# A change to a kernel

A Trainium2 kernel in Tile. Each change is traced through the code before it is run; then its result is given, and at the end why.

## The inputs

From the reference program:

~~~python
D_MODEL = 1024
BATCH = 1
SEQ = 256
DEPTH = 2
CTX_LEN = 256
GRID_W = 64
EPS = 1e-6
F32 = jnp.float32
HY_WIDTH = D_MODEL // 2
HY_ORDER = 2
HY_IN = (HY_ORDER + 1) * HY_WIDTH
HY_SHORT = 3
HY_BANDS = 16
HY_EMB = 2 * HY_BANDS + 1
HY_HIDDEN = 64
HY_DECAY_SLOW = -math.log(1e-2) / 1.5
HY_DECAY_FAST = -math.log(1e-2) / 0.3
HEAD_DIM = 64
N_Q_HEADS = (D_MODEL // 2) // HEAD_DIM
N_KV_HEADS = N_Q_HEADS // 4
Q_PER_KV = N_Q_HEADS // N_KV_HEADS
ATTN_WIDTH = N_Q_HEADS * HEAD_DIM
KV_WIDTH = N_KV_HEADS * HEAD_DIM
IN_EVEN = HY_IN + ATTN_WIDTH + 2 * KV_WIDTH
MIX_EVEN = HY_WIDTH + ATTN_WIDTH
ROPE_THETA = 10000.0
Q_BLOCK = 128
D_FF = 256 * ((8 * D_MODEL // 3 + 255) // 256)
S5_WIDTH = D_MODEL
S5_GROUP = 16
S5_GROUPS = S5_WIDTH // S5_GROUP
S5_STATE = 64
S5_DT_MIN = 1e-3
S5_DT_MAX = 1e-1
N_EXPERTS = 8
TOP_K = 2
D_FF_EXPERT = 7 * D_MODEL // 2
N_EVEN = (DEPTH + 1) // 2
N_ODD = DEPTH // 2
kernel_name = 'hybrid_hyena_gqa_s5_moe_dit'
~~~

The reference program's inputs, by name, type and shape:

~~~text
x: float32 [1, 256, 1024]
c: float32 [1, 1024]
ctx: float32 [1, 256, 1024]
c_ctx: float32 [1024]
ada_w: float32 [2, 1024, 6144]
ada_b: float32 [2, 6144]
norm_mix_pre: float32 [2, 1024]
norm_mix_post: float32 [2, 1024]
norm_ffn_pre: float32 [2, 1024]
norm_ffn_post: float32 [2, 1024]
ev_w_in: float32 [1, 1024, 2304]
ev_hy_conv_w: float32 [1, 3, 1536]
ev_hy_conv_b: float32 [1, 1536]
ev_hy_f_w1: float32 [1, 33, 64]
ev_hy_f_b1: float32 [1, 64]
ev_hy_f_w2: float32 [1, 64, 64]
ev_hy_f_b2: float32 [1, 64]
ev_hy_f_wout: float32 [1, 64, 2048]
ev_hy_freq: float32 [1, 64]
ev_hy_skip: float32 [1, 2, 512]
ev_q_norm: float32 [1, 64]
ev_k_norm: float32 [1, 64]
ev_w_out: float32 [1, 1024, 1024]
ev_ffn_w_gate: float32 [1, 1024, 2816]
ev_ffn_w_up: float32 [1, 1024, 2816]
ev_ffn_w_down: float32 [1, 2816, 1024]
od_w_in: float32 [1, 1024, 1024]
od_s5_lambda_re: float32 [1, 2, 64, 64]
od_s5_lambda_im: float32 [1, 2, 64, 64]
od_s5_log_step: float32 [1, 2, 64]
od_s5_b_re: float32 [1, 2, 64, 64, 16]
od_s5_b_im: float32 [1, 2, 64, 64, 16]
od_s5_c_re: float32 [1, 2, 64, 16, 64]
od_s5_c_im: float32 [1, 2, 64, 16, 64]
od_s5_d: float32 [1, 1024]
od_glu_w_a: float32 [1, 1024, 1024]
od_glu_w_b: float32 [1, 1024, 1024]
od_router: float32 [1, 1024, 8]
od_moe_w_gate: float32 [1, 8, 1024, 3584]
od_moe_w_up: float32 [1, 8, 1024, 3584]
od_moe_w_down: float32 [1, 8, 3584, 1024]
~~~

## The kernel

This version passes the check below. Parts that the changes do not touch are left out, as marked.

~~~python
import math
from contextlib import ExitStack
import numpy as np
import concourse.bass as bass
import concourse.tile as tile
from concourse import mybir
F32 = mybir.dt.float32
F32R = mybir.dt.float32r
BF16 = mybir.dt.bfloat16
I32 = mybir.dt.int32
AF = mybir.ActivationFunctionType
OP = mybir.AluOpType
AX = mybir.AxisListType
PSUM = bass.MemoryType.PSUM
P = 128
D = 1024
KD = D // P
TOK = 512
EPS = 1e-6
FF = 2816
NFT = FF // P
NE = 8
FFE = 3584
def build(tc, A, out, stages=("s0", "mix0", "ffn0", "mix1", "moe"), dbg=None):
    nc = tc.nc
    V, S, G, T, SY = nc.vector, nc.scalar, nc.gpsimd, nc.tensor, nc.sync
    dbg = dbg or {}
    es = ExitStack()
    def open_pool(st, name, bufs=1, space=None, side=None):
        kw = {"reuse_waits": "tile"}
        if space is not None:
            kw["space"] = space
        if side is not None:
            kw["side"] = side
        return st.enter_context(tc.tile_pool(name=name, bufs=bufs, **kw))
# ... lines 36 to 41 left out
    W_ = {"first": []}
    def open_w(st, name, raw, hl):
        W_["p"] = open_pool(st, name, 1, side="right")
        W_["hl"] = hl
        W_["ring"] = [lambda: W_["p"].tile([P, 2048], F32, tag="w", name="w", bufs=raw)] * raw
    open_w(es, "wp", 4, 4)
    apool = open_pool(es, "ada", side="right")
    def bank(name, tag="b", n=None):
        return W_["ps"].tile([P, 512], F32, tag=tag, name=name, bufs=n or W_["n"])
    def fbank(name):
        return psf.tile([P, 512], F32, tag="f", name=name, bufs=1)
    def open_ps(st, name, n):
        W_["ps"] = open_pool(st, name, 1, PSUM)
        W_["n"] = n
    def dump(name, ap):
        if name in dbg:
            SY.dma_start(dbg[name], ap)
    fill = []
    def step(n=1, jobs=fill):
        while n > 0 and jobs:
            try:
                next(jobs[0])
                n -= 1
            except StopIteration:
                jobs.pop(0)
    def drain():
        step(1 << 30)
    cpk = cp.tile([P, 712], F32, name="cpk")
# ... lines 70 to 76 left out
    cnd = hp.tile([32, P], F32, tag="hH", name="cnd")
# ... lines 78 to 84 left out
    rows = hp.tile([P, P], F32, tag="hL", name="rows")
    V.memset(rows, 0.0)
    epsc = cp.tile([P, 1], F32, name="epsc")
    V.memset(epsc, EPS)
    S.activation(cnd[0:16], cnd[0:16], AF.Silu)
    scol = cp.tile([P, KD, 32], F32, name="scol")
# ... lines 91 to 94 left out
    fqc = cp.tile([P, 3], F32, name="fqc")
    V.tensor_copy(fqc, pc[:, 16:19])
    cols = cp.tile([P, P], F32, name="cols")
# ... lines 98 to 101 left out
    def prow(r, n, src, w=P):
        G.dma_start(rows[r:r + n, 0:w], src)
    def param_cols():
        pc = fbank("pc")
        T.transpose(pc[:, 0:P], rows, ident)
        V.tensor_copy(cols, pc[:, 0:P])
    def tok_src(t):
        a = A["ctx"] if t < 2 else A["x"]
        return a[0, (t % 2) * P:(t % 2 + 1) * P, :]
    def raw_tile():
        if W_["first"]:
            return W_["first"].pop(0)()
        W_["ring"].append(W_["ring"].pop(0))
        return W_["ring"][-1]()
    def more_raw(*tiles):
        W_["ring"][:0] = [lambda t=t: t for t in tiles]
    def kload(w2d, k0, c0, n):
        nk = 2048 // n
        w = raw_tile()
        SY.dma_start(w.rearrange("p (k c) -> p k c", k=nk),
                     w2d[k0 * P:(k0 + nk) * P, c0:c0 + n].rearrange("(k p) c -> p k c", p=P))
        return w
    def wsplit(w, n=2048, eng=None):
        hl = []
        for i in range(2):
            h = W_["p"].tile([P, 1024], F32R, tag="wh", name="wh", bufs=W_["hl"])
            l = W_["p"].tile([P, 1024], F32R, tag="wl", name="wl", bufs=W_["hl"])
# ... lines 129 to 133 left out
        def get(o, n):
            h, l = hl[o // 1024]
            o %= 1024
            return h[:, o:o + n], l[:, o:o + n]
        return get
    def mm3(b, aH, aL, bH, bL, start, stop):
        T.matmul(b, aH, bH, start=start, stop=False)
        T.matmul(b, aL, bH, start=False, stop=False)
        T.matmul(b, aH, bL, start=False, stop=stop)
    def sqrt_table(after):
        d = sm.tile([P, 1], F32, tag="sqt", name="sqt")
        S.activation(d, after, AF.Sqrt, scale=0.0, bias=epsc)
    def split_to(h, l, src, eng=None):
        S.activation(h, src, AF.Copy)
        (eng or V).tensor_tensor(l, src, h.bitcast(F32), op=OP.subtract)
    def rsqrt_(ss, n, inv_n, name):
        v = sm.tile([P, n], F32, tag="rv%d" % n, name="rv")
        y = sm.tile([P, n], F32, tag=name, name="ry")
        q = sm.tile([P, n], F32, tag="rq%d" % n, name="rq")
        S.activation(q, ss, AF.Sqrt, scale=inv_n, bias=epsc)
        V.tensor_scalar(v, ss, inv_n, EPS, OP.mult, OP.add)
        V.reciprocal(y, q)
        V.tensor_tensor(q, y, y, op=OP.mult)
        V.scalar_tensor_tensor(q, q, -0.5, v, OP.mult, OP.mult)
        V.scalar_tensor_tensor(y, q, 1.5, y, OP.add, OP.mult)
        return y
    adr = tc.dram_tile([2, 2, 6 * D], F32, name="adr")
    acol = {}
    def ada_pair(layer, p):
        rb = apool.tile([P, 512], F32, tag="adb", name="adb")
        ac = cp.tile([P, 16, 2], F32, tag="ac%d%d" % (layer, p), name="acol")
# ... lines 165 to 168 left out
        if p > 0:
            gb = apool.tile([P, 512], F32, tag="adg", name="adg")
# ... lines 171 to 175 left out
        b = psa.tile([P, 512], F32, tag="a", name="adp", bufs=1)
# ... lines 177 to 196 left out
    def row_load(tp, src, tag):
        r = tp.tile([P, D], F32, tag=tag, name="row")
        S.dma_start(r, src.to_broadcast([P, D]))
        return r
    def gate_rows(layer, chunk, tp, streams=(0, 1)):
        return [row_load(tp, adr[layer, s:s + 1, chunk * D:(chunk + 1) * D], "grow%d" % s) for s in streams]
    def mod_cols(layer, chunk, gain_col):
        def col(c):
            o = (c % 2) * KD
            return acol[layer, c // 2][:, o:o + KD, :]
        Gc = cp.tile([P, KD, 2], F32, tag="mg%d%d" % (layer, chunk), name="mg")
        V.scalar_tensor_tensor(Gc, col(chunk + 1), 1.0, gain_col.unsqueeze(2).to_broadcast([P, KD, 2]),
                               OP.add, OP.mult)
        return Gc, col(chunk)
    def h_tiles(pool):
        return [pool.tile([P, KD, TOK], F32R, tag=t_, name=t_) for t_ in ("hH", "hL")]
    def prenorm(t, x_, xs, mod, h2, tp, perm=False):
        hH, hL = h2
        s = t // 2
        ss = sm.tile([P, 1], F32, tag="pss", name="pss")
        sq = tp.tile([P, D], BF16, tag="sq", name="sq")
# ... lines 218 to 222 left out
        for kh in range(2):
            b = bank("ptr")
            ht = tp.tile([P, 4, P], F32, tag="ht", name="ht", bufs=2)
# ... lines 226 to 247 left out
    def prenorm_all(mod, h2, tp, perm=False):
        for t in range(4):
            x_ = tp.tile([P, D], F32, tag="xs", name="xs", bufs=2)
            S.dma_start(x_, tok_src(t) if cur[0] is None else xd[cur[0]][t])
            for _ in prenorm(t, x_, x_, lambda: mod, h2, tp, perm):
                pass
    def boundary(t, x_, b2, rowg, mod, h2, tp, perm=False, store=None):
        postnorm(x_, b2, rowg, tp)
        if store is not None:
            SY.dma_start(store, x_)
        yield
        xs = tp.tile([P, D], F32, tag="xs", name="xs", bufs=2)
        yield from prenorm(t, x_, xs, lambda: mod, h2, tp, perm)
    def token_major(hH, hL, W, c0, cb_=None):
        bs = [bank("tm") for _ in range(4)]
        for u in range(2):
            get = wsplit(kload(W, 4 * u, c0, 512))
            for t in range(4):
                for kk in range(4):
                    k = 4 * u + kk
                    mm3(bs[t], hH[:, k, t * P:(t + 1) * P], hL[:, k, t * P:(t + 1) * P],
                        *get(kk * 512, 512), k == 0, k == KD - 1)
                if cb_ is not None:
                    cb_()
        return bs
    xd = [tc.dram_tile([4, P, D], F32, name="xd%d" % i) for i in range(3)]
    cur = [None]
    def xload(tp, ts=(0, 1, 2, 3)):
        xr = tp.tile([P, len(ts), D], F32, tag="xr", name="xr")
        for i, t in enumerate(ts):
            S.dma_start(xr[:, i, :], tok_src(t) if cur[0] is None else xd[cur[0]][t])
        return xr
    def xstore(xr, i, ts=(0, 1, 2, 3)):
        for j, t in enumerate(ts):
            SY.dma_start(xd[i][t], xr[:, j, :])
        cur[0] = i
    def postnorm(x_, b2, rowg, tp, ss=None, tmt=None, out_=None):
        if ss is None:
            ss = [None, None]
        tms = []
        for h in range(2):
            if ss[h] is None:
                ss[h] = sumsq(b2[h], tp, "Sel" if out_ else "psq")
        for h in range(2):
            tm = tmt() if tmt else tp.tile([P, 512], F32, tag="ptm", name="ptm", bufs=2)
            V.tensor_tensor(tm, b2[h], rowg[:, h * 512:(h + 1) * 512], op=OP.mult)
            tms.append(tm)
        s1 = sm.tile([P, 1], F32, tag="qs1", name="qs1")
        V.tensor_tensor(s1, ss[0], ss[1], op=OP.add)
        r = rsqrt_(s1, 1, 1.0 / D, "prs")
        for h in range(2):
            cs = slice(h * 512, (h + 1) * 512)
            V.scalar_tensor_tensor(x_[:, cs], tms[h], r, x_[:, cs], OP.mult, OP.add)
            if out_ is not None:
                (SY, S)[h].dma_start(out_[:, cs], x_[:, cs])
    def sumsq(b, tp, tag="psq"):
        ss = sm.tile([P, 1], F32, tag="qss", name="qss", bufs=4)
        sq = tp.tile([P, 512], BF16, tag=tag, name="psq", bufs=1)
        S.activation(sq, b, AF.Square, accum_out=ss)
        return ss
    NG = 64
# ... lines 309 to 312 left out
    TWO_PI = 2.0 * math.pi
    C1 = float(np.float32(6.28125))
    C2 = float(np.float32(TWO_PI - 6.28125))
    PI_LO = float(np.float32(3.1415925))
    MAGIC = 12582912.0
    def reduce_angle(a, n):
        V.tensor_scalar(n, a, 1.0 / TWO_PI, MAGIC, OP.mult, OP.add)
        V.tensor_scalar(n, n, -MAGIC, None, OP.add)
        V.scalar_tensor_tensor(a, n, -C1, a, OP.mult, OP.add)
        V.scalar_tensor_tensor(a, n, -C2, a, OP.mult, OP.add)
        V.tensor_scalar(a, a, PI_LO, -PI_LO, OP.min, OP.max)
    def s5_prep():
        with tc.tile_pool(name="s5c", bufs=1) as pc_, ExitStack() as es5:
            PEt = pc_.tile([P, 3, NG, 8], F32, name="PEt")
            PFt = pc_.tile([P, 3, NG, 8], F32, name="PFt")
            co = pc_.tile([P, 2, NG], F32, name="co")
            Kf = pc_.tile([P, NG, 16], F32, name="Kf")
            Kb = pc_.tile([P, NG, 16], F32, name="Kb")
            with tc.tile_pool(name="s5a", bufs=1) as pa:
                def small(nm):
                    return pa.tile([64, P], F32, tag=nm, name=nm)
# ... lines 334 to 337 left out
                dt = pa.tile([64, 2], F32, name="dt")
# ... lines 339 to 352 left out
                q4 = pa.tile([64, 4, P], F32, name="q4")
# ... lines 354 to 375 left out
                pw = pa.tile([P, 2, NG, 9], F32, name="pw")
# ... lines 377 to 379 left out
                u1 = pa.tile([P, NG, 4], F32, name="u1")
                u2 = pa.tile([P, NG, 4], F32, name="u2")
                def cmul(dst, x_, y_, w):
                    xr_, xi_ = x_
                    yr_, yi_ = y_
                    a_, b_ = u1[:, :, 0:w], u2[:, :, 0:w]
                    V.tensor_tensor(a_, xr_, yr_, op=OP.mult)
                    V.tensor_tensor(b_, xi_, yi_, op=OP.mult)
                    V.tensor_tensor(dst[0], a_, b_, op=OP.subtract)
                    V.tensor_tensor(a_, xr_, yi_, op=OP.mult)
                    V.tensor_tensor(b_, xi_, yr_, op=OP.mult)
                    V.tensor_tensor(dst[1], a_, b_, op=OP.add)
                def pws(lo, hi, bc=None):
                    r = [pw[:, i, :, lo:hi] for i in range(2)]
                    return r if bc is None else [x.to_broadcast([P, NG, bc]) for x in r]
# ... lines 395 to 397 left out
                lv = pa.tile([P, 5, 2, NG, 1], F32, name="lv")
# ... lines 399 to 402 left out
                ax = pa.tile([P, 5, 2, NG, 2], F32, name="ax")
# ... lines 404 to 416 left out
            pb_ = es5.enter_context(tc.tile_pool(name="s5b", bufs=1))
            Cz = pc_.tile([P, 2, 256], F32, name="Cz")
            G.memset(Cz, 0.0)
            for g8 in range(8):
                gs = slice(g8 * 8, g8 * 8 + 8)
                crow = pb_.tile([P, 2, P], F32, tag="crow", name="crow")
                bb = pb_.tile([P, 2, 8, 16], F32, tag="bb", name="bb")
# ... lines 424 to 432 left out
                C4 = pb_.tile([P, 4, 8, 16], F32, tag="C4", name="C4")
# ... lines 434 to 441 left out
                B4 = pb_.tile([P, 4, 8, 16], F32, tag="B4", name="B4")
                w_ = pb_.tile([P, 2, 8, 16], F32, tag="w_", name="w_")
# ... lines 444 to 452 left out
                for gh in range(2):
# ... lines 454 to 456 left out
                    def tab(t, r):
                        return t[:, r, g4, :].unsqueeze(3).to_broadcast(sh4)
                    def vec(x, r):
                        return x[:, r, l4, :].unsqueeze(2).to_broadcast(sh4)
                    ET = pb_.tile([P, 2, 4, 8, 16], F32, tag="ET", name="ET", bufs=2)
                    tm = pb_.tile([P, 4, 8, 16], F32, tag="etm", name="etm")
# ... lines 463 to 468 left out
                    def et(r, g):
                        return ET[:, r, g].rearrange("p j k -> p (j k)")
                    e_ = pb_.tile([P, 4, 256], F32, tag="e_", name="e_")
# ... lines 472 to 477 left out
                    ks = pb_.tile([P, P], F32, tag="ks", name="ks")
                    S.activation(ks, kb[:, 0:P], AF.Copy)
                    for g2 in range(2):
                        b = W_["ps"].tile([P, 512], F32, tag="s5", name="s5e", bufs=2)
# ... lines 482 to 490 left out
                    F_ = pb_.tile([P, 4, 2, 8, 16], F32, tag="F_", name="F_")
                    tm = pb_.tile([P, 4, 8, 16], F32, tag="etm", name="etm")
# ... lines 493 to 500 left out
            with tc.tile_pool(name="s5d", bufs=1) as pd:
                tm = pd.tile([P, NG, 16], F32, name="dtm")
                kz_ = pd.tile([P, NG, 16], F32, name="kz0")
# ... lines 504 to 514 left out
    def hid(ft):
        i = ft // 8
        if i not in hids:
            hids[i] = hp.tile([P, 8, TOK], F32, tag=("hH", "hL")[i], name="hid")
        return hids[i][:, ft % 8, :]
    Fg, Fu, Fd = A["ev_ffn_w_gate"][0], A["ev_ffn_w_up"][0], A["ev_ffn_w_down"][0]
    def ffn_act(b, sg, act, f, tp):
        if act:
            sg = tp.tile([P, 512], F32, tag="sg", name="sg", bufs=2)
            S.activation(sg, b, AF.Silu)
            return sg
        V.tensor_tensor(hid(f), b, sg, op=OP.mult)
    def ffn_first(h2, tp, tag):
        hH, hL = h2
# ... lines 529 to 541 left out
    if "mix0" in stages:
        es0, es1, esB = ExitStack(), ExitStack(), ExitStack()
        open_ps(esB, "psB", 6)
        if True:
            mk = open_pool(es0, "mk")
            dH = mk.tile([P, 2048], F32R, name="dftH")
            dL = mk.tile([P, 2048], F32R, name="dftL")
            fwd = [d[:, 0:1024].rearrange("p (k f) -> p k f", k=2) for d in (dH, dL)]
            inv = [d[:, 1024:2048].rearrange("p (k t) -> p k t", k=4) for d in (dH, dL)]
            KA = mk.tile([P, 2, 1024], F32, name="KA")
            KZ = mk.tile([P, 2, 1024], F32, name="KZ")
            KB = mk.tile([P, 1024], F32, name="KB")
# ... lines 554 to 556 left out
            zT = fp.tile([33, 256], F32, name="zT")
            SY.dma_start(zT, A["k_z"])
            w1 = fp.tile([33, 2, 64], F32, name="w1")
            S.dma_start(w1[:, 0, :], A["ev_hy_f_w1"][0])
            V.tensor_copy(w1[:, 1, :], w1[:, 0, :])
            w2 = fp.tile([64, 2, 64], F32, name="w2")
# ... lines 563 to 569 left out
            dec = fp.tile([P, 2, 2, 512], F32, name="dec")
            G.dma_start(dec, A["k_dec"].rearrange("p (t w c) -> p t w c", t=2, w=2))
            xs0 = pn.tile([P, 4, D], F32, name="xs0")
# ... lines 573 to 583 left out
            fb = fp.tile([P, 2], F32, name="fb")
            V.tensor_tensor(fb, fqc[:, 1:3], fq.to_broadcast([P, 2]), op=OP.mult)
            def sin_layer(pre, j):
                a = fp.tile([P, 256], F32, tag="sa", name="sa")
                n = fp.tile([P, 256], F32, tag="sn", name="sn")
                h = fp.tile([P, 256], F32, tag="sh%d" % j, name="sh")
                V.tensor_scalar(a, pre, fq, fb[:, j:j + 1], OP.mult, OP.add)
                reduce_angle(a, n)
                S.activation(h, a, AF.Sin)
                return h
# ... lines 594 to 600 left out
            h2s = fp.tile([P, 256], F32R, name="h2s")
            S.activation(h2s, h2, AF.Copy)
            V.tensor_tensor(h2s[64:128], h2[64:128], h2s[64:128].bitcast(F32), op=OP.subtract)
            sg = fp.tile([P, 2, 1024], F32, name="sg")
            df = fp.tile([P, 2, 1024], F32, name="df")
            for t in range(2):
                for o in range(2):
                    bs = [bank("f3") for _ in range(2)]
                    us = []
                    for h in range(2):
                        for i, w in enumerate(wo(h * 1024 + o * 512, 512)):
                            T.matmul(bs[h], h2s[:, t * P:(t + 1) * P], w, start=(i == 0), stop=(i == 1))
                        u = fp.tile([P, 512], F32, tag="u%d" % h, name="u")
# ... lines 614 to 666 left out
            dump("hH", hH.bitcast(F32))
            dump("hL", hL.bitcast(F32))
            esF.close()
            mp = open_pool(es0, "m0")
# ... lines 671 to 674 left out
            vtok = mp.tile([P, 4, 512], F32, name="vtok")
            z1tok = mp.tile([P, 4, 512], F32, name="z1tok")
            z2T = mp.tile([P, 4, TOK], F32, name="z2T")
            vt = mp.tile([P, 4, 128], F32, name="vt")
            qT = mp.tile([P, 4, TOK], F32, name="qT")
            kz = mp.tile([P, 2, TOK], F32, name="kz")
            G.memset(kz, 0.0)
            gq = mp.tile([P, 2, 64], F32, name="gq")
            G.dma_start(gq[:, 0, :], A["ev_q_norm"].to_broadcast([P, 64]))
            G.dma_start(gq[:, 1, :], A["ev_k_norm"].to_broadcast([P, 64]))
            def qk_norm(q3, n, g):
                sq = pj.tile([P, 512], F32, tag="sqh", name="sqh", bufs=1)
                ssq = sm.tile([P, n], F32, tag="ssq%d" % n, name="ssq")
                sq3 = sq[:, 0:n * 64].rearrange("p (h d) -> p h d", h=n)
                S.activation(sq3, q3, AF.Square)
                V.tensor_reduce(ssq, sq3, axis=AX.X, op=OP.add)
                r = rsqrt_(ssq, n, 1.0 / 64, "rqk")
                V.tensor_tensor(q3, q3, r.unsqueeze(2).to_broadcast([P, n, 64]), op=OP.mult)
                V.tensor_tensor(q3, q3, g.unsqueeze(1).to_broadcast([P, n, 64]), op=OP.mult)
            def do_rope(q3, n, t):
# ... lines 695 to 697 left out
                a1 = pj.tile([P, 8, 32], F32, tag="ra1", name="ra1", bufs=1)[:, 0:n]
                a2 = pj.tile([P, 8, 32], F32, tag="ra2", name="ra2", bufs=1)[:, 0:n]
                a3 = pj.tile([P, 8, 32], F32, tag="ra3", name="ra3", bufs=1)[:, 0:n]
# ... lines 701 to 707 left out
            def k_post(t, k_):
                k3 = k_.rearrange("p (h d) -> p h d", h=2)
                qk_norm(k3, 2, gq[:, 1, :])
                if t >= 2:
                    do_rope(k3, 2, t)
                def tr():
                    b = bank("kT")
                    T.transpose(b[:, 0:P], k_, ident)
                    V.tensor_copy(kz[0:64, 0, t * P:(t + 1) * P], b[0:64, 0:P])
                    V.tensor_copy(kz[64:128, 1, t * P:(t + 1) * P], b[64:128, 0:P])
                late.append(tr)
            def q_post(t, q_):
                q3 = q_.rearrange("p (h d) -> p h d", h=8)
                qk_norm(q3, 8, gq[:, 0, :])
                if t >= 2:
                    do_rope(q3, 8, t)
                def tr():
                    b = bank("qT")
                    for a in range(4):
                        T.transpose(b[:, a * P:(a + 1) * P], q_[:, a * P:(a + 1) * P], ident)
                    S.activation(qT[:, :, t * P:(t + 1) * P], b.rearrange("p (a q) -> p a q", a=4), AF.Copy)
                late.append(tr)
            get = wsplit(kload(Win, 0, 2048, 256))
            for t in range(4):
                b = bank("kv")
                for k in range(KD):
                    mm3(b[:, 0:256], hH[:, k, t * P:(t + 1) * P], hL[:, k, t * P:(t + 1) * P],
                        *get(k * 256, 256), k == 0, k == KD - 1)
                k_ = pj.tile([P, 128], F32, tag="k_", name="k_", bufs=4)
                S.activation(k_, b[:, 0:128], AF.Copy)
                S.activation(vt[:, t, :], b[:, 128:256], AF.Copy)
                post.append((k_post, t, k_))
            qb = token_major(hH, hL, Win, 1536, step)
            for t in range(4):
                q_ = pj.tile([P, 512], F32, tag="q_", name="q_", bufs=4)
# ... lines 743 to 745 left out
            def z_tr(z, dst, ct):
                def tr():
                    tt = bank("hyt")
                    for t in range(4):
                        T.transpose(tt[:, t * P:(t + 1) * P], z[:, t * P:(t + 1) * P], ident)
                    S.activation(dst[:, :, ct * P:(ct + 1) * P],
                                 tt.rearrange("p (t c) -> p t c", t=4), AF.Copy)
                return tr
            for c in range(3):
                for ct in range(4):
# ... lines 756 to 758 left out
                    for k in range(KD):
                        mm3(b, *get(k * 256 + (ct % 2) * P, P), hH[:, k, :], hL[:, k, :], k == 0, k == KD - 1)
                    for f in late:
                        f()
# ... lines 763 to 765 left out
                    z = z2T[:, ct, :] if c == 2 else pj.tile([P, TOK], F32, tag="zc", name="zc", bufs=2)
# ... lines 767 to 788 left out
            yH = hp.tile([P, KD, TOK], F32R, tag="hH", name="yH")
            yL = hp.tile([P, KD, TOK], F32R, tag="hL", name="yL")
            def conv_spec(src, o):
                Y = lt.tile([P, 4, 512], F32, tag="Y", name="Y")
                cs = slice(o * 512, (o + 1) * 512)
                get = wsplit(src.rearrange("p t c -> p (t c)"), 1024)
                for f in range(2):
# ... lines 796 to 801 left out
                    t2 = lt.tile([P, 512], F32, tag="st2", name="st2")
# ... lines 803 to 805 left out
                    t4 = lt.tile([P, 512], F32, tag="st4", name="st4")
# ... lines 807 to 810 left out
            def hyena0(s):
                Y = conv_spec(vtok[:, 2 * s:2 * s + 2, :], 0)
                for t in range(2):
                    b = bank("c0", "cv", 2)
                    for k in range(4):
                        ts = slice(t * P, (t + 1) * P)
                        mm3(b, inv[0][:, k, ts], inv[1][:, k, ts], *Y(k * 512, 512), k == 0, k == 3)
                    zt = z1tok[:, 2 * s + t, :]
                    V.tensor_tensor(zt, b, zt, op=OP.mult)
            def hyena1(s):
                Y = conv_spec(z1tok[:, 2 * s:2 * s + 2, :], 1)
                for c in range(4):
                    b = bank("c1", "cv", 2)
                    for k in range(4):
                        mm3(b[:, 0:256], *Y(k * 512 + c * P, P), inv[0][:, k, :], inv[1][:, k, :], k == 0, k == 3)
                    y = lt.tile([P, 256], F32, tag="yh", name="yh", bufs=2)
                    V.tensor_tensor(y, b[:, 0:256], z2T[:, c, s * 256:(s + 1) * 256], op=OP.mult)
                    split_to(yH[:, c, s * 256:(s + 1) * 256], yL[:, c, s * 256:(s + 1) * 256], y)
            def attn(s, h):
# ... lines 830 to 832 left out
                PT = lt.tile([P, 4, 256], F32, tag="PT", name="PT", bufs=2)
                for t2 in range(2):
# ... lines 835 to 837 left out
                    mx = sm.tile([P, 4], F32, tag="mx", name="mx", bufs=4)
                    V.tensor_reduce(mx[:, 0:1], b[:, 0:n], axis=AX.X, op=OP.max)
                    V.tensor_scalar(mx[:, 1:2], mx[:, 0:1], -0.125, None, OP.mult)
                    p = lt.tile([P, 512], F32, tag="p", name="p", bufs=2)
# ... lines 842 to 868 left out
            for i, (s_, h) in enumerate(heads):
                if i in convs:
                    convs[i][0](convs[i][1])
                PT = attn(s_, h)
# ... lines 873 to 881 left out
        esD = ExitStack()
        hq = open_pool(esQ, "hq", side="right")
        op_ = open_pool(esD, "wo")
        open_ps(esD, "psD", 2)
        xr = xload(op_)
        gm = gate_rows(0, 2, op_)
        modf = mod_cols(0, 3, gffn0)
        Wo = A["ev_w_out"][0]
        h2 = hH, hL = h_tiles(hq)
        for p in range(2):
            ys = {}
            for h in range(2):
# ... lines 894 to 902 left out
                for t in range(2):
                    ys[t, h] = op_.tile([P, 512], F32, tag="ys%d%d" % (t, h), name="ys")
                    S.activation(ys[t, h], bs[t], AF.Copy)
            for t in range(2):
                tt = 2 * p + t
                fill.append(boundary(tt, xr[:, tt, :], [ys[t, 0], ys[t, 1]], gm[p], modf, h2, op_,
                                     store=xd[0][tt]))
            if p == 0:
                step(2)
        cur[0] = 0
        ffn_first(h2, op_, "o")
        dump("xm", xr)
        esD.close()
    if "ffn0" in stages:
# ... lines 917 to 919 left out
        hids[2] = fp.tile([P, NFT - 16, TOK], F32, name="hid")
        if "mix0" not in stages:
# ... lines 922 to 926 left out
            tp = open_pool(es1, "ffn")
            hq = open_pool(esQ, "hq", side="right")
            h2 = hH, hL = h_tiles(hq)
            prenorm_all(mod_cols(0, 3, gffn0), h2, tp)
            es1.close()
# ... lines 932 to 938 left out
        for f2 in range(1, NFT // 2):
            sgs = []
            for W in (Fg, Fu):
                get = wsplit(kload(W, 0, f2 * 256, 256))
                for f in range(2):
                    b = bank("gu")
                    for k in range(KD):
                        mm3(b, *get(k * 256 + f * P, P), hH[:, k, :], hL[:, k, :], k == 0, k == KD - 1)
                    if W is Fg:
                        sgs.append(ffn_act(b, None, True, None, gu))
# ... lines 949 to 961 left out
        modm = mod_cols(1, 0, gmix[1])
        h2 = hH, hL = h_tiles(hq)
        for p in range(2):
            xr = xload(dp, (2 * p, 2 * p + 1))
            bs = [[bank("dn", "dn", 4) for _ in range(2)] for t in range(2)]
            for f2 in range(NFT // 2):
                get = wsplit(kload(Fd, 2 * f2, 0, 1024))
                dd = []
                for f in range(2):
                    dH = dp.tile([P, 256], F32R, tag="dH", name="dH", bufs=4)
                    dL = dp.tile([P, 256], F32R, tag="dL", name="dL", bufs=4)
# ... lines 973 to 982 left out
            if p == 0:
                ys = [[dp.tile([P, 512], F32, tag="ys%d%d" % (t, h), name="ys") for h in range(2)] for t in range(2)]
# ... lines 985 to 999 left out
    def route_setup(mp, tp, hf):
        rt = tp.tile([P, KD, NE], F32, name="rt")
# ... lines 1002 to 1004 left out
        gn = tp.tile([P, D], F32, tag="xT", name="gn", bufs=2)
        S.dma_start(gn, A["norm_ffn_pre"][1:2].to_broadcast([P, D]))
        Gr, shr = mod_cols(1, 3, gffn1)
        Rm = tp.tile([P, KD, 32], F32, name="Rm")
        G.memset(Rm, 0.0)
        V.tensor_tensor(Rm[:, :, 0:NE], rt, Gr[:, :, 1:2].to_broadcast([P, KD, NE]), op=OP.mult)
        shB = tp.tile([P, KD, P], F32, tag="xT", name="shB", bufs=2)
# ... lines 1012 to 1015 left out
        crow = tp.tile([P, NE], F32, name="crow")
        V.tensor_copy(crow, b[:, 0:NE])
        V.scalar_tensor_tensor(sc, sc, 1.0, gn, OP.add, OP.mult)
        hfS = hp.tile([P, 2, 2, D], F32R, tag="hH", name="hfS")
        R_.update(tp=tp, hf=hf, sh=sh, sc=sc, Rm=Rm, crow=crow, hfH=hfS[:, 0], hfL=hfS[:, 1])
        for nm in ("lg", "rk", "sel", "gate", "posm"):
            R_[nm] = mp.tile([P, 2, NE], F32, name=nm)
        R_["cnt"] = mp.tile([P, NE], F32, name="cnt")
    def route_tile(t, x_):
        tp, lg, rk, sel, posm = [R_[n] for n in ("tp", "lg", "rk", "sel", "posm")]
        xT = tp.tile([P, KD, P], F32, tag="xT", name="xT", bufs=2)
# ... lines 1027 to 1031 left out
        ss = sm.tile([P, 1], F32, tag="pss", name="pss")
        sq = tp.tile([P, D], BF16, tag="sq", name="sq")
# ... lines 1034 to 1040 left out
        pt = tp.tile([P, P], F32, tag="lgp", name="lgp", bufs=2)
# ... lines 1042 to 1045 left out
        c1 = tp.tile([P, NE, NE], F32, tag="c1", name="c1", bufs=2)
        c2 = tp.tile([P, NE, NE], F32, tag="c2", name="c2", bufs=2)
# ... lines 1048 to 1062 left out
    def route_rows(t, x_):
        hf, r = R_["hf"][:, t, :], rr[t]
        for h in range(2):
            cs = slice(h * 512, (h + 1) * 512)
            V.scalar_tensor_tensor(hf[:, cs], x_[:, cs], r, R_["sc"][:, cs], OP.mult, OP.mult)
            V.tensor_tensor(hf[:, cs], hf[:, cs], R_["sh"][:, cs], op=OP.add)
            split_to(R_["hfH"][:, t, cs], R_["hfL"][:, t, cs], hf[:, cs], G)
    def route_slots(tp, e2):
        Sel = tp.tile([P, 2, 2, P], F32R, tag="Sel", name="Sel", bufs=1)
        for t in range(2):
            for e in range(2):
                V.tensor_scalar(Sel[:, t, e, :], iota, R_["posm"][:, t, e2 * 2 + e:e2 * 2 + e + 1], None, OP.is_equal)
        return Sel
    def route_gates(tp):
        lg, rk, sel = R_["lg"], R_["rk"], R_["sel"]
        m = [tp.tile([P, 2, NE], F32, name="m%d" % i) for i in range(2)]
        v = [tp.tile([P, 2, 1], F32, name="v%d" % i) for i in range(2)]
        tq = tp.tile([P, 2, NE], F32, name="tq")
# ... lines 1081 to 1096 left out
    def route_scatter(tp, Sel):
        SelT = tp.tile([P, 2, 256], F32R, tag="SelT", name="SelT", bufs=1)
        b = bank("selT", "x")
        for e in range(2):
            for t in range(2):
                o = e * 256 + t * P
                T.transpose(b[:, o:o + P], Sel[:, t, e, :].bitcast(F32), ident)
        S.activation(SelT, b.rearrange("p (e t) -> p e t", e=2), AF.Copy)
        return SelT
    def hd_tile():
        hds[0] ^= 1
        return apool.tile([P, 512], F32, tag=("adb", "adg")[hds[0]], name="hd")
    def moe_space():
        x1 = hp.tile([P, 2, 2048], F32, tag="hL", name="x1w")
        mw = moep.tile([P, 2, 2048], F32, name="mw")
        more_raw(x1[:, 0], x1[:, 1], mw[:, 0], mw[:, 1])
    def moe_first(sp):
        r = W_["ring"]
        z = hq.tile([P, 2, 2048], F32, tag="hH", name="zw")
        once = [moep.tile([P, 2048], F32, tag=tag, name="yw") for tag in ("y", "acc")]
        W_["first"] = r + [lambda t=t: t for t in (*once, sp[:, 0], z[:, 0], z[:, 1], sp[:, 1])]
        r += [lambda: z[:, 0], lambda: z[:, 1]]
        for u in range(2):
            first[0, u] = wsplit(kload(A["od_moe_w_gate"][0, 0], 4 * u, 0, 512), eng=G)
    first, hds = {}, [0]
    esZ, es3, es6 = ExitStack(), ExitStack(), ExitStack()
    if "mix1" in stages:
        if "ffn0" not in stages:
# ... lines 1125 to 1129 left out
            tp = open_pool(es6, "pn1")
            hq = open_pool(esQ, "hq", side="right")
            h2 = hH, hL = h_tiles(hq)
            prenorm_all(mod_cols(1, 0, gmix[1]), h2, tp, True)
            es6.close()
            fill2 = [ada_pair(1, 1), ada_pair(1, 2)]
        open_ps(es6, "psM", 6)
        mp = open_pool(es3, "m1")
        ax = mp.tile([P, 5, 2, NG, 2], F32, name="axl")
        S.dma_start(ax.rearrange("p l w g r -> p l w (g r)"), dA)
        U = []
        for h in range(2):
            U.append(mp.tile([P, 32 * 64 + 64], F32, tag="U%d" % h, name="U"))
            G.memset(U[h][:, 32 * 64:], 0.0)
        XS, St = {}, {}
        HG = NG // 2
        def evac(dst, src, act):
            if act:
                S.activation(dst, src, AF.Copy)
            else:
                V.tensor_copy(dst, src)
        def s5_in(h, cb_=None):
            utm = mp.tile([P, HG, 4, 16], F32, tag="utm", name="utm")
            bs = token_major(hH, hL, A["od_w_in"][0], h * 512, cb_)
            for jp in range(4):
                evac(utm[:, :, jp, :], bs[jp].rearrange("p (g k) -> p g k", g=HG), jp % 2 or h)
# ... lines 1156 to 1188 left out
        def s5_scan(h):
# ... lines 1190 to 1192 left out
            for l in range(5):
# ... lines 1194 to 1197 left out
                t1 = mp.tile([P, 16, HG, 2], F32, tag="ct1", name="ct1")[:, 0:n]
                t2 = mp.tile([P, 16, HG, 2], F32, tag="ct2", name="ct2")[:, 0:n]
# ... lines 1200 to 1208 left out
            for t_ in range(32):
# ... lines 1210 to 1213 left out
                t1 = mp.tile([P, HG, 2], F32, tag="st1", name="st1", bufs=2)
                t2 = mp.tile([P, HG, 2], F32, tag="st2", name="st2", bufs=2)
# ... lines 1216 to 1218 left out
                s_ = mp.tile([P, HG, 2], F32, tag="st3", name="st3", bufs=3)
# ... lines 1220 to 1235 left out
        def s5_readout(h, yb_):
            for u in range(4):
                w = raw_tile()
                SY.dma_start(w.rearrange("p (j s c) -> p j s c", j=4, s=2),
                             dF[:, h * HG:(h + 1) * HG].rearrange("p (j s) c -> p j s c", j=4)[:, :, 2 * u:2 * u + 2])
                for s2 in range(2):
                    gs = (2 * u + s2) % 4
                    for r in range(2):
                        for j in range(4):
                            o = (j * 2 + s2) * 256 + r * P
                            T.matmul(yb_[u // 2][32 * j:32 * j + 32, gs * P:(gs + 1) * P],
                                     St[h][:, :, j * 8 + 2 * u + s2, r], w[:, o:o + P], start=False, stop=(gs == 3 and r == 1))
        def s5_out(h, yb_):
            yt = mp.tile([P, 8, P], F32, tag="yt", name="yt")
            z = mp.tile([P, 4, 256], F32, tag="z", name="z")
# ... lines 1251 to 1262 left out
        GLU = ("od_glu_w_b", "od_glu_w_a")
        glb = {}
        def glu_part(h, ab, u, cb_=None, ts=(0, 1), get=None):
            if u == 0 and 0 in ts:
                glb[h, ab] = [bank("gl", "gl", 4) for _ in range(2)]
            if get is None:
                get = wsplit(kload(A[GLU[ab]][0], 4 * u, h * 512, 512))
            for t in ts:
                for kk in range(4):
                    k = 4 * u + kk
                    mm3(glb[h, ab][t], zS[:, 0, k, t * P:(t + 1) * P], zS[:, 1, k, t * P:(t + 1) * P],
                        *get(kk * 512, 512), k == 0, k == KD - 1)
                if cb_ is not None:
                    cb_()
        XS[0] = hp.tile([P, 2, 32, HG, 2], F32, tag="hH", name="X0")
        s5_in(0)
        s5_chunks(0)
        St[0] = mp.tile([P, 32, HG, 2], F32, tag="St0", name="St0")
        fill.append(s5_scan(0))
        s5_in(1, lambda: step(3))
        XS[1] = hp.tile([P, 2, 32, HG, 2], F32, tag="hL", name="X1")
        zS = hq.tile([P, 2, KD, 256], F32R, tag="hH", name="zS")
# ... lines 1285 to 1290 left out
        St[1] = mp.tile([P, 32, HG, 2], F32, tag="St1", name="St1")
# ... lines 1292 to 1315 left out
        sp = hq.tile([P, 2, 2048], F32, tag="hL", name="sp")
# ... lines 1317 to 1320 left out
        def glu_act(h, ab, t):
            o = ov[t][:, h, :]
            if ab == 0:
                S.activation(o, glb[h, 0][t], AF.Sigmoid)
            else:
                V.tensor_tensor(o, o, glb[h, 1][t], op=OP.mult)
                ssv[t][h] = sumsq(o, gp_)
        for h, ab in ((0, 0), (0, 1), (1, 0)):
# ... lines 1329 to 1331 left out
            for t in range(2):
                glu_act(h, ab, t)
        sqrt_table(ov[1][:, 1, 0:1])
        gets = [wsplit(kload(A[GLU[1]][0], 4 * u, 512, 512)) for u in range(2)]
        for t in range(2):
# ... lines 1337 to 1346 left out
    def overflow_expert(ei, op_, mp, m2, dP, hfH, hfL, acc, Wg, Wu, Wd, NC):
        pg = op_.tile([P, 4], F32, name="pg")
        SY.dma_start(pg, dP[bass.ds(ei, 1)].rearrange("o p c -> p (o c)"))
        s2 = m2.tile([P, 512], F32R, tag="mdH", name="s2")
        for t in range(2):
            V.tensor_scalar(s2[:, t * P:(t + 1) * P], iota, pg[:, t:t + 1], None, OP.is_equal)
        b = bank("os", "x")
        for t in range(2):
            T.transpose(b[:, t * P:(t + 1) * P], s2[:, t * P:(t + 1) * P].bitcast(F32), ident)
        s2T = m2.tile([P, 512], F32, tag="SelT", name="s2T", bufs=1)
        V.tensor_copy(s2T[:, 0:256], b[:, 0:256])
        xg = m2.tile([P, KD, 256], F32, tag="xgL", name="xg2", bufs=1)
        for k in range(KD):
            b = bank("og", "x")
            for i, (src, t) in enumerate(((hfH, 0), (hfH, 1), (hfL, 0), (hfL, 1))):
                T.matmul(b[:, 0:P], src[:, t, k * P:(k + 1) * P], s2[:, t * P:(t + 1) * P],
                         start=(i == 0), stop=(i == 3))
            V.tensor_copy(xg[:, k, 0:P], b[:, 0:P])
        def wdyn(W, k0, c0, n):
            nk = 2048 // n
            w = raw_tile()
            SY.dma_start(w.rearrange("p (k c) -> p k c", k=nk),
                         W[bass.ds(ei, 1), k0 * P:(k0 + nk) * P, c0:c0 + n].rearrange("o (k p) c -> p (o k) c", p=P))
            return w
        yb = [bank("oy", "yb") for _ in range(2)]
        for c in range(NC):
            bs = []
            for W in (Wg, Wu):
                b = bank("ogu", "gu")
                for u in range(2):
                    w = wdyn(W, 4 * u, c * 512, 512)
                    for kk in range(4):
                        k = 4 * u + kk
                        T.matmul(b, xg[:, k, 0:P], w[:, kk * 512:(kk + 1) * 512], start=(k == 0), stop=(k == KD - 1))
                bs.append(b)
            hd = hd_tile()
            S.activation(hd, bs[0], AF.Silu)
            V.tensor_tensor(hd, bs[1], hd, op=OP.mult)
            b = bank("oht", "mt", 1)
            for f in range(4):
                T.transpose(b[:, f * P:(f + 1) * P], hd[:, f * P:(f + 1) * P], ident)
            hT = m2.tile([P, 512], F32, tag="mdL", name="ohT")
            V.tensor_copy(hT, b)
            for u in range(2):
                w = wdyn(Wd, c * 4 + 2 * u, 0, 1024)
                for f2 in range(2):
                    f = 2 * u + f2
                    for h in range(2):
                        cs = slice(f2 * 1024 + h * 512, f2 * 1024 + (h + 1) * 512)
                        T.matmul(yb[h], hT[:, f * P:(f + 1) * P], w[:, cs], start=(c == 0 and f == 0),
                                 stop=(c == NC - 1 and f == 3))
        y = mp.tile([P, D], F32, tag="y", name="oy")
        for h in range(2):
            V.tensor_copy(y[:, h * 512:(h + 1) * 512], yb[h])
        for t in range(2):
            for h in range(2):
                b = bank("osc", "x")
                cs = slice(h * 512, (h + 1) * 512)
                T.matmul(b, s2T[:, t * P:(t + 1) * P], y[:, cs], start=True, stop=True)
                V.scalar_tensor_tensor(acc[:, t, cs], b, pg[:, 2 + t:3 + t], acc[:, t, cs], OP.mult, OP.add)
    if "moe" in stages:
        es4 = ExitStack()
        if "mix1" not in stages:
# ... lines 1410 to 1413 left out
            xr = xload(moep, (2, 3))
            hq = open_pool(esQ, "hq", side="right")
            moe_space()
            sp = hq.tile([P, 2, 2048], F32, tag="hL", name="sp")
# ... lines 1418 to 1421 left out
            for t in range(2):
                route_tile(t, xr[:, t, :])
                route_rows(t, xr[:, t, :])
        Wg, Wu, Wd = A["od_moe_w_gate"][0], A["od_moe_w_up"][0], A["od_moe_w_down"][0]
        CAP = P
        mp = moep
        hfH, hfL, gate, posm, cnt = [R_[n] for n in ("hfH", "hfL", "gate", "posm", "cnt")]
        es3.close()
        es6.close()
        esA.close()
        open_ps(es4, "psX", 2)
        if True:
            m2 = open_pool(es4, "moe2", 2)
            def gather(e2):
                if e2 % 2:
                    xB = hq.tile([P, 2, KD, 256], F32R, tag="hL", name="xB")
                    xH, xL = xB[:, 0], xB[:, 1]
                else:
                    xH = m2.tile([P, KD, 256], F32R, tag="xgH", name="xgH", bufs=1)
                    xL = m2.tile([P, KD, 256], F32R, tag="xgL", name="xgL", bufs=1)
                Sel = route_slots(m2, e2)
                for k2 in range(KD // 2):
                    for src, dst, act in ((hfH, xH, True), (hfL, xL, False)):
                        b = bank("xg", "x")
                        for k in range(2):
                            kc = (k2 * 2 + k) * P
                            for t in range(2):
                                T.matmul(b[:, k * 256:(k + 1) * 256], src[:, t, kc:kc + P],
                                         Sel[:, t].rearrange("p e s -> p (e s)"),
                                         start=(t == 0), stop=(t == 1))
                        o = dst[:, k2 * 2:k2 * 2 + 2, :]
# ... lines 1453 to 1455 left out
                        else:
                            V.tensor_copy(o, i_)
                sels[e2] = Sel
                return xH, xL
            NC, pend_hd = FFE // 512, [None]
            def up_chunk(e, c, xH, xL, so):
                bs = []
                for i, W in enumerate((Wg, Wu)):
                    b = bank("mgu", "gu")
                    for u in range(2):
                        get = first.pop((i, u), None) or wsplit(kload(W[e], 4 * u, c * 512, 512))
                        for kk in range(4):
                            k = 4 * u + kk
                            mm3(b, xH[:, k, so:so + P], xL[:, k, so:so + P], *get(kk * 512, 512),
                                k == 0, k == KD - 1)
                    bs.append(b)
                hd = hd_tile()
                S.activation(hd, bs[0], AF.Silu)
                pend_hd[0] = hd
                V.tensor_tensor(hd, bs[1], hd, op=OP.mult)
                b = bank("mht", "mt", 1)
                for f in range(4):
                    T.transpose(b[:, f * P:(f + 1) * P], hd[:, f * P:(f + 1) * P], ident)
                dH = m2.tile([P, 512], F32R, tag="mdH", name="mdH")
                dL = m2.tile([P, 512], F32R, tag="mdL", name="mdL")
                split_to(dH, dL, b)
                return dH, dL
            def down_chunk(e, c, dH, dL, yb):
                for u in range(2):
                    get = wsplit(kload(Wd[e], c * 4 + 2 * u, 0, 1024))
                    for f2 in range(2):
                        f = 2 * u + f2
                        fs = slice(f * P, (f + 1) * P)
                        for h in range(2):
                            mm3(yb[h], dH[:, fs], dL[:, fs], *get(f2 * 1024 + h * 512, 512),
                                c == 0 and f == 0, c == NC - 1 and f == 3)
            def scatter(acc, e, yH, yL):
                for t in range(2):
                    for h in range(2):
                        b = bank("sct", "x")
                        cs = slice(h * 512, (h + 1) * 512)
                        T.matmul(b, SelT[e // 2][:, e % 2, t * P:(t + 1) * P], yH[:, cs], start=True, stop=False)
                        T.matmul(b, SelT[e // 2][:, e % 2, t * P:(t + 1) * P], yL[:, cs], start=False, stop=True)
                        V.scalar_tensor_tensor(acc[:, t, cs], b, gate[:, t, e:e + 1], acc[:, t, cs],
                                               OP.mult, OP.add)
            def finish(e, yb):
                y = mp.tile([P, 2, D], F32R, tag="y", name="ym")
                yH, yL = y[:, 0], y[:, 1]
                for h in range(2):
                    cs = slice(h * 512, (h + 1) * 512)
                    split_to(yH[:, cs], yL[:, cs], yb[h])
                return e, yH, yL
            xs_, sels, SelT = {}, {}, {}
            xs_[0] = gather(0)
            dump("lg", R_["lg"])
            route_gates(mp)
            dump("gate", gate)
            pend, done, ybs = None, None, {}
            for i in range(NE * NC + 1):
                e, c = divmod(i, NC)
                if i < NE * NC:
                    if c == 0:
                        ybs[e] = [bank("yb", "yb") for _ in range(2)]
                    d = up_chunk(e, c, *xs_[e // 2], (e % 2) * P)
                else:
                    d = None
                if done is not None:
                    scatter(acc, *done)
                    done = None
                if pend is not None:
                    pe_, pc__, pd_ = pend
                    down_chunk(pe_, pc__, pd_[0], pd_[1], ybs[pe_])
                    if pc__ == NC - 1:
                        done = finish(pe_, ybs.pop(pe_))
                pend = (e, c, d)
                if i == 2:
                    acc = mp.tile([P, 2, D], F32, tag="acc", name="acc")
                    G.memset(acc, 0.0)
                if c == 2 and e % 2 == 0 and e < NE:
                    SelT[e // 2] = route_scatter(m2, sels[e // 2])
                if c == 4 and e % 2 == 1 and e < NE - 1:
                    xs_[e // 2 + 1] = gather(e // 2 + 1)
                if i == NE * NC - 1:
                    gfr = m2.tile([P, D], F32, tag="xgH", name="gfr", bufs=1)
                    S.dma_start(gfr, adr[1, 1:2, 5 * D:6 * D].to_broadcast([P, D]))
            sqrt_table(pend_hd[0][:, 0:1])
            scatter(acc, *done)
            if CAP < 2 * P:
                mxc = mp.tile([1, 1], F32, name="mxc")
                mxi = mp.tile([1, 1], I32, name="mxi")
                V.tensor_reduce(mxc, cnt[0:1, :], axis=AX.X, op=OP.max)
                V.tensor_copy(mxi, mxc)
                rv = nc.values_load(mxi[0:1, 0:1], min_val=0, max_val=2 * P)
                dP = tc.dram_tile([NE, P, 4], F32, name="dP")
                with tc.tile_pool(name="ovf", bufs=1) as op_:
                    with tc.If(rv > CAP):
                        pk = op_.tile([P, NE, 4], F32, name="pk")
                        V.tensor_scalar(pk[:, :, 0:2], posm.rearrange("p t e -> p e t"), float(-CAP), None, OP.add)
                        V.tensor_copy(pk[:, :, 2:4], gate.rearrange("p t e -> p e t"))
                        SY.dma_start(dP.rearrange("e p c -> p e c"), pk)
                        with tc.For_i(0, NE, 1) as ei:
                            overflow_expert(ei, op_, mp, m2, dP, hfH, hfL, acc, Wg, Wu, Wd, NC)
            for t in range(2):
                postnorm(xr[:, t, :], [acc[:, t, 0:512], acc[:, t, 512:1024]], gfr, m2, None, hd_tile,
                         out[0, t * P:(t + 1) * P, :])
        es4.close()
# ... lines 1562 to 1565 left out
def consts():
    L = 256
# ... lines 1568 to 1575 left out
    col = np.tile(np.arange(64, dtype=f32), 4)
# ... lines 1577 to 1610 left out
_INS = ['x', 'c', 'ctx', 'c_ctx', 'ada_w', 'ada_b', 'norm_mix_pre', 'norm_mix_post', 'norm_ffn_pre',
# ... lines 1612 to 1616 left out
_OUTS = [((1, 256, 1024), 'float32')]
def kernel(**inputs):
# ... lines 1619 to 1624 left out
    for name, a in src.items():
        a = np.ascontiguousarray(a)
        arrays[f"in_{name}_dram"] = a
        args[name] = nc.dram_tensor(f"in_{name}_dram", a.shape, mybir.dt.from_np(a.dtype), kind="ExternalInput").ap()
    outs = []
    for i, (shape, dtype) in enumerate(_OUTS):
        dt = mybir.dt.from_np(np.dtype(dtype))
        outs.append(nc.dram_tensor(f"out_{i}_dram", shape, dt, kind="ExternalOutput").ap())
# ... lines 1633 to 1638 left out
~~~

## The check

Each version is built for the chip and then run in the instruction-level simulator with its race detector on. The run must end, and the outputs must be finite and agree with the reference within bounds. A version can fail by a data race, a semaphore race, a deadlock, NaN or inf, wrong values, a read of memory that it has not written, or a refusal by the build. The simulator fills memory that was never written with NaN and refuses most reads of bytes that still belong to an earlier tile. Tile gives a tile its slot at its first write; tiles of one tag take their slots in the order in which the code first writes them, while other ready work may be reordered; a deadlock over slots is found when the kernel is built. The race detector takes semaphore waits and drains, with what follows from them, as order. Queue order serves between TensorE's matmuls and transposes, except in the row-tile case below; on another engine it does not order a compute instruction's write after an earlier compute instruction's read, whatever the distance. It also counts as data races, when nothing orders them, two engines on one PSUM bank and 32-partition quadrant, reads included; two matmuls from different row tiles of one tiling mode into one bank and quadrant; and two Pool instructions in which different Q7 cores both read or both write the same 16 partitions, the cores being counted from each operand's start partition. A wait on an engine's compute instruction covers its earlier compute instructions. Most reads of SBUF or PSUM bytes last written under another tensor's name are refused, padding included.

## Change 1, to the kernel above

~~~diff
--- before.py
+++ after.py
@@ -1344,7 +1344,7 @@
         for t in range(2):
             route_rows(t, xr[:, t, :])
         dump("xm1", xr)
-    def overflow_expert(ei, op_, mp, m2, dP, hfH, hfL, acc, Wg, Wu, Wd, NC):
+    def overflow_expert(ei, op_, hq, m2, dP, hfH, hfL, acc, Wg, Wu, Wd, NC):
         pg = op_.tile([P, 4], F32, name="pg")
         SY.dma_start(pg, dP[bass.ds(ei, 1)].rearrange("o p c -> p (o c)"))
         s2 = m2.tile([P, 512], F32R, tag="mdH", name="s2")
@@ -1353,7 +1353,7 @@
         b = bank("os", "x")
         for t in range(2):
             T.transpose(b[:, t * P:(t + 1) * P], s2[:, t * P:(t + 1) * P].bitcast(F32), ident)
-        s2T = m2.tile([P, 512], F32, tag="SelT", name="s2T", bufs=1)
+        s2T = m2.tile([P, 512], F32, tag="Sel", name="s2T", bufs=1)
         V.tensor_copy(s2T[:, 0:256], b[:, 0:256])
         xg = m2.tile([P, KD, 256], F32, tag="xgL", name="xg2", bufs=1)
         for k in range(KD):
@@ -1395,7 +1395,7 @@
                         cs = slice(f2 * 1024 + h * 512, f2 * 1024 + (h + 1) * 512)
                         T.matmul(yb[h], hT[:, f * P:(f + 1) * P], w[:, cs], start=(c == 0 and f == 0),
                                  stop=(c == NC - 1 and f == 3))
-        y = mp.tile([P, D], F32, tag="y", name="oy")
+        y = hq.tile([P, D], F32, tag="hL", name="oy")
         for h in range(2):
             V.tensor_copy(y[:, h * 512:(h + 1) * 512], yb[h])
         for t in range(2):
@@ -1457,7 +1457,7 @@
                             V.tensor_copy(o, i_)
                 sels[e2] = Sel
                 return xH, xL
-            NC, pend_hd = FFE // 512, [None]
+            NC = FFE // 512
             def up_chunk(e, c, xH, xL, so):
                 bs = []
                 for i, W in enumerate((Wg, Wu)):
@@ -1471,7 +1471,6 @@
                     bs.append(b)
                 hd = hd_tile()
                 S.activation(hd, bs[0], AF.Silu)
-                pend_hd[0] = hd
                 V.tensor_tensor(hd, bs[1], hd, op=OP.mult)
                 b = bank("mht", "mt", 1)
                 for f in range(4):
@@ -1538,8 +1537,6 @@
                 if i == NE * NC - 1:
                     gfr = m2.tile([P, D], F32, tag="xgH", name="gfr", bufs=1)
                     S.dma_start(gfr, adr[1, 1:2, 5 * D:6 * D].to_broadcast([P, D]))
-            sqrt_table(pend_hd[0][:, 0:1])
-            scatter(acc, *done)
             if CAP < 2 * P:
                 mxc = mp.tile([1, 1], F32, name="mxc")
                 mxi = mp.tile([1, 1], I32, name="mxi")
@@ -1554,7 +1551,9 @@
                         V.tensor_copy(pk[:, :, 2:4], gate.rearrange("p t e -> p e t"))
                         SY.dma_start(dP.rearrange("e p c -> p e c"), pk)
                         with tc.For_i(0, NE, 1) as ei:
-                            overflow_expert(ei, op_, mp, m2, dP, hfH, hfL, acc, Wg, Wu, Wd, NC)
+                            overflow_expert(ei, op_, hq, m2, dP, hfH, hfL, acc, Wg, Wu, Wd, NC)
+            sqrt_table(epsc)
+            scatter(acc, *done)
             for t in range(2):
                 postnorm(xr[:, t, :], [acc[:, t, 0:512], acc[:, t, 512:1024]], gfr, m2, None, hd_tile,
                          out[0, t * P:(t + 1) * P, :])
~~~

### Trace

1. Inventory, in diff order.
 - `overflow_expert` takes `hq` where it took `mp`.
 - `s2T` moves from tag "SelT" to tag "Sel" in `m2`, still [P,512] F32 with bufs=1.
 - `oy` moves from `mp` tag "y" to `hq` tag "hL", [P,D] F32.
 - `pend_hd` goes: its definition, and the store in `up_chunk`.
 - `sqrt_table(pend_hd[0][:, 0:1])` and `scatter(acc, *done)` leave the place before the overflow block.
 - The call inside `tc.For_i` passes `hq`.
 - `sqrt_table(epsc)` and `scatter(acc, *done)` appear after the overflow block and before `postnorm`. They touch `acc`, `SelT[3]`, the "y" tile, `gate` and PSUM tag "x".

2. Names first. In the printed body of `overflow_expert`, `mp` occurred only in `y = mp.tile(...)`, and that line now uses `hq`. `gather` allocates `xB` from the same `hq`, so the pool is in scope and open in this stage. `pend_hd` had three uses, in its definition, the store and the `sqrt_table` call, and the diff removes all three. No dangling name remains.

3. Which expert does the moved scatter carry? NC is 3584/512 = 7, and i runs 0..56.
 - First trips: i=0 leaves `pend=(0,0,d)`. i=1 runs `down_chunk(0,0)`. i=2 creates and zeroes `acc`.
 - Middle: i=49 gives e=7, c=0. `pend` is (6,6), so `finish(6)` sets `done`. At i=50 `scatter(acc, 6)` runs and `done` becomes None.
 - Last: i=56 gives e=8, c=0 and d=None. `done` is None on entry, `down_chunk(7,6)` runs, then `done = finish(7)`.
 After the loop `done=(7,yH,yL)`, and it is scattered exactly once after the block. No expert is lost or doubled.

4. Does the "y" slot survive the block? `moep` has one buffer for "y". The tile of `finish(7)` now lives until the late scatter. An `oy` under tag "y" inside the block would wait on that scatter, which comes later in the code. `oy` is now in `hq` "hL". Inside the block `mp` is asked for nothing: `pg` and `pk` come from `op_`, while `mxc` and `mxi` are separate tags allocated before the If. The slot question closes on `y = hq.tile([P, D], F32, tag="hL", name="oy")`.

5. Does `SelT[3]` survive? It is written at e=6, c=2, i=44, by `SelT[e // 2] = route_scatter(m2, sels[e // 2])`. `scatter(7)` reads index e//2 = 3, slice e%2 = 1. The tag has one buffer, and its only other user in the block was `s2T`, which has moved away. Selection bytes for expert 7 therefore remain intact.

6. Who holds "Sel" when `s2T` needs it? `gather(3)` is called at e=5, c=4 and writes Sel number 3. Its matmuls read it there, and the transposes of `route_scatter` read it at i=44. `gather(4)` would need e=7, but the condition `e < NE - 1` refuses that. No later reader of Sel[3] is printed, so the slot can be released before the block. Both shapes are 512 four-byte columns, 2048 bytes, with bufs=1, so the tag does not grow. `s2T` is written in columns 0:256 and the osc matmul reads `s2T[:, t * P:(t + 1) * P]` for t=0,1, the same 256. No unwritten or older byte is read.

7. After the block, `sumsq(..., "Sel")` writes a BF16 square tile in that slot from ScalarE. If the branch is not taken, `s2T` never ran; could the ScalarE write overtake the old reads of Sel[3]? It reads `acc`, which the late scatter writes on VectorE from PSUM filled by TensorE. Those matmuls follow the i=44 transposes on TensorE, and the Trainium skill's TensorE page says matmuls start and complete in program order. The data chain TensorE, VectorE, ScalarE orders it. On the taken path, the osc matmuls that read `s2T` also precede the late matmuls.

8. Who holds "hL" of `hq`? After the "hL" tiles of `h_tiles(hq)` came `sp`, then `xB` for e2=1, then `xB` for e2=3. The last is read by `up_chunk(7,6)` at i=55. The ring gains only `z[:, 0]` and `z[:, 1]`, tag "hH". `sp` slices sit in the one-shot `W_["first"]` list, and `xB` was already taking that slot from them. `oy` needs 4096 bytes inside the 16384 of `xB`. Both halves of `oy` are written by `V.tensor_copy(y[:, h * 512:(h + 1) * 512], yb[h])` before the matmul reads `y[:, cs]`. Its copies depend on matmuls issued after the last reads of `xB`. No later "hL" tile is printed. This closes for every one of the eight iterations, since the default back edge is a full barrier.

9. PSUM. The late scatter takes four "sct" tiles from tag "x", two banks.
 - Branch not taken: their earlier readers are `scatter(6)` on VectorE and evacuations from gather and route_scatter. The late matmul needs `yL` and `yH` from `finish(7)`, later work on VectorE and ScalarE, so its waits cover those readers.
 - Branch taken: osc was read in the loop, and the back edge drains.
 Tags gu 2, x 2, yb 2, mt 1 still make 7 banks of 8. Each scatter group opens with start=True and closes before its bank is read. No conflict appears.

10. Is `acc` right in both branches? Overflow adds to `acc` with `V.scalar_tensor_tensor(acc[:, t, cs], ...)`, then expert 7 adds with the same kind of line. Addition merely changes order, a float32 rounding matter. `postnorm` still comes last. Inside the block `hfH`, `hfL`, `gate` and `posm` are read only, so the late read of `gate[:, t, 7:8]` sees the same values. `gfr` in "xgH" is untouched, and `xg2` still uses "xgL".

11. `sqrt_table(epsc)` computes Sqrt(0·eps+eps) into a [P,1] tile. `epsc` is filled by `V.memset(epsc, EPS)` at the start, and it serves as input and bias, both reads. The result is unused. Losing the tie to `hd` can only move a table load; values do not depend on it. The `hd` tiles lose one reader, so `hd_tile` in `postnorm` waits on fewer accesses, with its real readers still tracked.

12. Left-out lines of `gather`, the rest of the ring setup and the close of `esQ` do not bear on a changed operand. SBUF does not grow: every moved tile goes into a larger or equal slot.

13. Weighing: no fault was found. The riskiest new access is the late read of the "y" tile and `SelT[3]` across the conditional loop. The two retagging lines for `oy` and `s2T` close it, because nothing in the block now asks for either held slot. A residual chance lies in the builder's handling of tiles live across If and For_i. The version is forecast to run to the end with matching values.

Verdict before the run: it passes the check (chance of passing: 88 in 100).

### Result

The version passed the check.

## Why change 1 passed

A near version deadlocked:

~~~text
DeadlockException: Deadlock detected!
Tile s2T_17658 (needed by I-17633, BassTileConditionalBlock from kernel.py::1548) is waiting for a slot of tag 'SelT' of pool 'moe2' (bufs=1); all of that tag's slots are held by SelT_15964.
If the tiles on a line above must be live at the same time, raise bufs= for their tag or give some of them another tag.
  line 1632, in kernel: with tile.TileContext(nc) as tc:
~~~

From that version to this one:

~~~diff
--- before.py
+++ after.py
@@ -1345,5 +1345,5 @@
             route_rows(t, xr[:, t, :])
         dump("xm1", xr)
-    def overflow_expert(ei, op_, mp, m2, dP, hfH, hfL, acc, Wg, Wu, Wd, NC):
+    def overflow_expert(ei, op_, hq, m2, dP, hfH, hfL, acc, Wg, Wu, Wd, NC):
         pg = op_.tile([P, 4], F32, name="pg")
         SY.dma_start(pg, dP[bass.ds(ei, 1)].rearrange("o p c -> p (o c)"))
@@ -1354,5 +1354,5 @@
         for t in range(2):
             T.transpose(b[:, t * P:(t + 1) * P], s2[:, t * P:(t + 1) * P].bitcast(F32), ident)
-        s2T = m2.tile([P, 512], F32, tag="SelT", name="s2T", bufs=1)
+        s2T = m2.tile([P, 512], F32, tag="Sel", name="s2T", bufs=1)
         V.tensor_copy(s2T[:, 0:256], b[:, 0:256])
         xg = m2.tile([P, KD, 256], F32, tag="xgL", name="xg2", bufs=1)
@@ -1396,5 +1396,5 @@
                         T.matmul(yb[h], hT[:, f * P:(f + 1) * P], w[:, cs], start=(c == 0 and f == 0),
                                  stop=(c == NC - 1 and f == 3))
-        y = mp.tile([P, D], F32, tag="y", name="oy")
+        y = hq.tile([P, D], F32, tag="hL", name="oy")
         for h in range(2):
             V.tensor_copy(y[:, h * 512:(h + 1) * 512], yb[h])
@@ -1552,5 +1552,5 @@
                         SY.dma_start(dP.rearrange("e p c -> p e c"), pk)
                         with tc.For_i(0, NE, 1) as ei:
-                            overflow_expert(ei, op_, mp, m2, dP, hfH, hfL, acc, Wg, Wu, Wd, NC)
+                            overflow_expert(ei, op_, hq, m2, dP, hfH, hfL, acc, Wg, Wu, Wd, NC)
             sqrt_table(epsc)
             scatter(acc, *done)
~~~

Moving `scatter(acc, *done)` after the `tc.If` block keeps two more tiles live across it. `done` is then expert 7, so `SelT[3]` and the tile from `finish(7)`, tag "y", must stay live across the conditional. The place most easily broken is a tile inside `overflow_expert` that asks for either tag.

`s2T = m2.tile([P, 512], F32, tag="Sel", name="s2T", bufs=1)` keeps the first safe. The last `Sel` is read by `route_scatter` at i=44 and no further `gather` follows, so its slot can be freed. `y = hq.tile([P, D], F32, tag="hL", name="oy")` keeps the second safe, since the last `xB` is read up to i=55.

The near version left `s2T` on "SelT". Its message says `s2T_17658` waits for a slot of tag 'SelT' with bufs=1, held by `SelT_15964`. The conditional block needed that slot, while its holder was released only by the scatter coded after the block. The original kernel also used "SelT", but there the scatter stood before the block.

The message does not name tag "y". A like deadlock with only that tag left unchanged is likely and not run. The rule that decides, that a slot is held until its tile's last use, is not stated in the message, which names the waiting tile and the holder; it is inferred from them and from the order of uses in the code.

On a chip. No chip run of this version is shown, and a pass in the simulator leaves that open.

The trace in hindsight. Steps 4 to 6 decided it; they name both held tags and show that "Sel" is free. Step 8 is false in "The ring gains only `z[:, 0]` and `z[:, 1]`": `more_raw` in `moe_space` also adds `x1[:, 0]`, `x1[:, 1]`, `mw[:, 0]`, `mw[:, 1]`. These lie in `hp` and `moep`, so the answer for `hq` "hL" stands. Recounted and right: NC 7, i=44, 49, 55 and 56, 2048, 4096 and 16384 bytes, 7 banks.

Step 4's "one buffer" for "y" rests on the left-out opening of `moep`. Step 12 sets left-out lines aside. The pass settles the doubt about tiles held across `tc.If` and `tc.For_i` while building. Whether the run took the overflow branch is not shown.

To carry over. When a tile's last use is moved past a conditional block, list the single-slot tags it keeps held and check that no tile written inside the block asks for one of them. For each tag a block tile is moved to, find the last read of that tag's present holder.
